# A change to a kernel

A Trainium2 kernel in raw Bass. Each change is traced through the code before it is run; then its result is given, and at the end why.

## The inputs

From the reference program:

~~~python
D_MODEL = 1024
BATCH = 1
SEQ = 1024
DEPTH = 1
CHUNK = 64
GDN_DK = 128
GDN_DV = 128
GDN_HEADS = D_MODEL // GDN_DV
GDN_QK_W = GDN_HEADS * GDN_DK
GDN_V_W = GDN_HEADS * GDN_DV
GDN_CONV = 4
GDN_CONV_W = 2 * GDN_QK_W + GDN_V_W
L2_EPS = 1e-6
RMS_EPS = 1e-6
SWA_HEAD_DIM = 64
SWA_Q_HEADS = D_MODEL // SWA_HEAD_DIM
SWA_KV_HEADS = 2
SWA_GROUP = SWA_Q_HEADS // SWA_KV_HEADS
SWA_Q_W = SWA_Q_HEADS * SWA_HEAD_DIM
SWA_KV_W = SWA_KV_HEADS * SWA_HEAD_DIM
WINDOW = 128
WIN_CHUNKS = WINDOW // CHUNK
N_BUCKETS = 32
MAX_DISTANCE = 128
PROJ_SIZES = (GDN_CONV_W, GDN_V_W, GDN_HEADS, GDN_HEADS, SWA_Q_W, SWA_KV_W, SWA_KV_W, D_MODEL, D_MODEL)
PROJ_WIDTH = sum(PROJ_SIZES)
N_GROUPS = 4
EXPERTS_PER_GROUP = 8
N_EXPERTS = N_GROUPS * EXPERTS_PER_GROUP
TOP_K = 2
EXPERT_FF = D_MODEL // 2
EXPERT_BLOCK = 256
LN_EPS = 1e-5
DEEPNORM_ALPHA = (2 * DEPTH) ** 0.25
DEEPNORM_BETA = (8 * DEPTH) ** -0.25
kernel_name = 'hybrid_gdn_swa_sink_hmoe_deepnorm_block'
~~~

The reference program's inputs, by name, type and shape:

~~~text
x: float32 [1, 1024, 1024]
c: float32 [1, 1024]
ln_in_g: float32 [1024]
ln_in_b: float32 [1024]
rel_bias: float32 [32, 16]
w_ada: float32 [1, 1024, 6144]
b_ada: float32 [1, 6144]
w_in: float32 [1, 1024, 7440]
conv_w: float32 [1, 4, 3072]
a_log: float32 [1, 8]
dt_bias: float32 [1, 8]
gdn_norm_w: float32 [1, 128]
sinks: float32 [1, 16]
w_out: float32 [1, 1024, 1024]
ln1_g: float32 [1, 1024]
ln1_b: float32 [1, 1024]
w_group: float32 [1, 1024, 4]
b_group: float32 [1, 4]
w_router: float32 [1, 1024, 32]
b_router: float32 [1, 32]
w_gate: float32 [1, 32, 1024, 512]
w_up: float32 [1, 32, 1024, 512]
w_down: float32 [1, 32, 512, 1024]
ln2_g: float32 [1, 1024]
ln2_b: float32 [1, 1024]
~~~

## The kernel

This version passes the check below. Parts that the changes do not touch are left out, as marked.

~~~python
from contextlib import ExitStack
import numpy as np
import concourse.bass as bass
from concourse import mybir
F32 = mybir.dt.float32
F16 = mybir.dt.float16
U32 = mybir.dt.uint32
I32 = mybir.dt.int32
ALU = mybir.AluOpType
ACT = mybir.ActivationFunctionType
X = mybir.AxisListType.X
P = 128
D = 1024
T = 1024
KC = D // P
TC = T // P
CHUNK = 64
H = 8
QH = 16
DH = 64
KEYS = 3 * CHUNK
# ... lines 22 to 27 left out
NB = 2 * T // P + E
# ... lines 29 to 32 left out
W_SCALE = 64.0
# ... lines 34 to 38 left out
for _name, _w in (("ident", P), ("ones", P), ("cum", P), ("chunk_ones", P), ("half", 2 * P), ("ident_chunk", CHUNK), ("mask_t", CHUNK),
# ... lines 40 to 57 left out
def constants():
# ... lines 59 to 68 left out
    put("half", np.concatenate([(i < CHUNK) * np.ones((1, P)), (i >= CHUNK) * np.ones((1, P))], 1))
# ... lines 70 to 78 left out
    put("token", n // 2 * P + n % 2 * T + i + 1.0)
# ... lines 80 to 91 left out
    def settle(self):
        self.eng.wait_ge(self.sem, self.base + self.n)
# ... lines 94 to 130 left out
def split_dense_high(nc, m, act, i, quarter=None):
    n = WIDE if i == 0 else 2 * P
    ks, done = (slice(0, KC), 4) if quarter is None else (slice(2 * quarter, 2 * quarter + 2), 1)
    act.wait_ge(m.w_in[i % 2], (i // 2 + 1) * 16 + (16 if i % 2 == 0 else 0))
    nc.scalar.activation(m.w16[:, i % 2, 0, ks, 0:n], m.w_ring[:, i % 2, ks, 0:n], ACT.Identity, scale=W_SCALE).then_inc(m.w_hi, done)
def split_dense_low(nc, m, dve, i, quarter=None):
    n = WIDE if i == 0 else 2 * P
    ks, done = (slice(0, KC), 4) if quarter is None else (slice(2 * quarter, 2 * quarter + 2), 1)
    dve.wait_ge(m.w_hi, 4 * i + (4 if quarter is None else quarter + 1))
    nc.vector.scalar_tensor_tensor(m.w16[:, i % 2, 1, ks, 0:n], m.w_ring[:, i % 2, ks, 0:n], W_SCALE, m.w16[:, i % 2, 0, ks, 0:n],
                                   ALU.mult, ALU.subtract).then_inc(m.w_lo, done)
# ... lines 142 to 145 left out
def split_gates_high(nc, m, act, n, js=slice(0, 3)):
    act.wait_ge(m.gate_in[n % 2], (n // 2 + 1) * 48)
    nc.scalar.activation(m.gate16[n % 2][:, js, 0], m.gate_ring[n % 2][:, js], ACT.Identity, scale=W_SCALE).then_inc(m.gate_hi, js.stop - js.start)
def split_gates_low(nc, m, dve, n, js=slice(0, 3)):
# ... lines 150 to 152 left out
def gate_products(nc, m, pe, n, j, first, end):
    for i in range(first, end):
        half, t = i // (3 * KC), i % (3 * KC)
        k, (wp, up) = t // 3, PASSES[t % 3]
        last = pe.matmul(m.ps[:, 2 * j + half, :], m.gate16[n % 2][:, j, wp, k, :], m.u[:, up, k, half * 512:half * 512 + 512],
# ... lines 158 to 160 left out
def prepare(nc, m, a):
# ... lines 162 to 164 left out
    with ExitStack() as ctx:
# ... lines 166 to 172 left out
        shift = m.sb("ln_minus_mean_rstd", [P, TC], ctx=ctx)
        stats = m.sb("ln_stats", [P, TC, 2, 6], ctx=ctx)
        std = m.sb("ln_std", [P, TC], ctx=ctx)
        eps = m.sb("ln_eps", [P, 1], ctx=ctx)
        sig_c = m.sb("sigmoid_c", [P, KC], ctx=ctx)
        one_sc = m.sb("one_plus_scale", [P, KC], ctx=ctx)
        u32 = m.sb("u_float32", [P, 4, 512], ctx=ctx)
        rel = m.sb("rel_bias", [BUCKETS, QH], ctx=ctx)
        rel_rows = m.sb("bias_by_distance", [QH, 320], ctx=ctx)
        mv, rstd = m.ln_mv, m.ln_rstd
        table_in, rest_in, vecs_in, small_in, x_in = m.sem("table_in"), m.sem("table_rest_in"), m.sem("vecs_in"), m.sem("small_in"), [m.sem(f"x_in{c}") for c in range(4)]
        wada_in = [m.sem(f"w_ada_in{n}") for n in range(len(GROUPED))]
        vecs_t, vecs_ok, sig_ok, silu_ok, ada_mm, part_ok, cols_mm = (m.sem(n) for n in (
            "vecs_transposed", "vecs_ready", "sig_c_ready", "silu_c_ready", "ada_summed", "ada_partial_ready", "ada_columns"))
        row_ok = [m.sem(f"ada_row_ready{n}") for n in range(2)]
        shift_ok = m.sem("ln_shift_ready")
        var_ok, std_ok, z_ok, ada_ok, zt = m.sem("var_ready"), m.sem("std_ready"), m.sem("z_ready"), m.sem("ada_ready"), m.sem("z_transposed")
        u32_even, u32_odd, hi_ok, ut_ok = m.sem("u_float32_even"), m.sem("u_float32_odd"), m.sem("u_high_ready"), m.sem("ut_ready")
        rel_in, bias_mm, bias_rows = m.sem("rel_bias_in"), m.sem("bias_rows_summed"), m.sem("bias_rows_copied")
        dve_p = m.sem("dve_steps_prepare")
        ps = m.ps
        w_view = a["w_ada"][0].rearrange("(k p) n -> p k n", p=P)
        x_view = a["x"][0].rearrange("(c p) d -> p c d", p=P)
        block = ctx.enter_context(nc.Block())
        @block.sync
        def _(sp):
# ... lines 199 to 209 stand in the diff
            load_dense(m, a, sp, 1)
            sp.wait_ge(bias_rows, 1)
            sp.dma_start(m.bias_dram.rearrange("i h x -> h i x"), rel_rows[:].rearrange("h (o x) -> h o x", o=1).to_broadcast([QH, COPIES, 320])
                         ).then_inc(m.bias_out, 16)
            sp.wait_ge(small_in, 16)
            sp.wait_ge(m.bias_out, 16)
        @block.tensor
        def _(pe):
# ... lines 218 to 223 left out
                pe.wait_ge(wada_in[k // 2 if k < 6 else k - 3], 16)
                for n in range(ON_TENSOR):
                    last = pe.matmul(ps[0:1, ROW[n], :], m.silu_c[:, k:k + 1], wada[:, k, n * 512:(n + 1) * 512], start=(k == 0), stop=(k == KC - 1))
                    if k == KC - 1:
                        last.then_inc(ada_mm, 1)
            def columns(n):
                pe.wait_ge(row_ok[n], 1)
                for j in range(4 * n, 4 * n + 4):
# ... lines 232 to 245 stand in the diff
                for t, (wp, up) in enumerate(PASSES):
                    last = pe.matmul(ps[:, half, :], m.w16[:, 0, wp, k, 0:P], m.u[:, up, k, half * 512:half * 512 + 512],
                                     start=(k == 0 and t == 0), stop=(k == KC - 1 and t == 2))
                if k == KC - 1:
                    last.then_inc(m.k_mm, 1)
# ... lines 251 to 267 stand in the diff
                if n == 8:
                    pe.wait_ge(rel_in, 16)
                    pe.wait_ge(rest_in, 16)
                    pe.matmul(ps[0:QH, 7, 0:320], rel[:], m.const("one_hot", BUCKETS), start=True, stop=True).then_inc(bias_mm, 1)
            for n in range(2 * KC - 4, 2 * KC):
                keys(n)
        @block.scalar
# ... lines 275 to 302 stand in the diff
            step(nc.vector.memset(eps[:], LN_EPS))
            dve.wait_ge(vecs_t, 1)
# ... lines 305 to 322 stand in the diff
                if k == 0:
                    last = nc.vector.tensor_scalar(part[:], piece, m.silu_c[:, 0:1], None, ALU.mult)
                else:
                    step.settle()
                    last = nc.vector.scalar_tensor_tensor(part[:], piece, m.silu_c[:, k:k + 1], part[:], ALU.mult, ALU.add)
                if k < KC - 1:
                    step(last)
            last.then_inc(part_ok, 1)
            dve.wait_ge(ada_mm, 2)
            nc.vector.tensor_copy(ada_row[:, 512:D], ps[0:1, ROW[1], :]).then_inc(row_ok[1], 1)
            dve.wait_ge(cols_mm, 1 + ON_TENSOR)
            step(nc.vector.tensor_tensor(ada[:], ps[:, 6, 0:2 * KC], m.vecs[:, 8:8 + 2 * KC], ALU.add))
            step.settle()
            step(nc.vector.tensor_scalar(one_sc[:], ada[:, KC:2 * KC], 1.0, None, ALU.add))
            step.settle()
            step(nc.vector.tensor_tensor(m.mod[:, 0, :], one_sc[:], m.vec("ln_in_g"), ALU.mult))
            step(nc.vector.tensor_tensor(m.mod[:, 1, :], one_sc[:], m.vec("ln_in_b"), ALU.mult))
# ... lines 340 to 359 stand in the diff
def attention(nc, m, a):
    QUADS = QH // 4
    STEPS = QUADS * TC
    DENSE = 3 * TC
    PER_UNIT = 14
    ENDS = {(3 * KC * (j + 1) - 1) // PER_UNIT: j for j in range(4)}
    SPLIT_AT = {first + q: (i, q) for i, first in ((3, 1), (4, TC), (5, 2 * TC), (6, 3 * TC)) for q in range(4)}
    with ExitStack() as ctx:
        w16 = m.w16
        qt = m.sb("q_transposed", [P, KC, T], ctx=ctx)
        kt = m.sb("k_transposed", [P, 2, CHUNK + T], ctx=ctx)
        vtok = m.sb("v_tokens", [P, TC + 1, P], ctx=ctx)
        bias = m.sb("bias", [P, QH, KEYS], ctx=ctx)
# ... lines 373 to 384 left out
        ps, sinks = m.ps, m.small[:, 16:32]
        place = lambda t: (t // TC, t % TC)
        side_rows = [slice(0, DH), slice(DH, P)]
        block = ctx.enter_context(nc.Block())
        @block.sync
        def _(sp):
            sp.wait_ge(m.bias_out, 16)
            for i in range(P // COPIES):
                sp.dma_start(bias[i * COPIES:(i + 1) * COPIES], bass.AP(tensor=m.bias_dram.tensor, offset=127 - i * COPIES,
# ... lines 394 to 398 left out
        def _(pe):
            def q_unit(n, first, end):
                j, half = n // 2, n % 2
# ... lines 402 to 409 left out
                for t in range(first, end):
                    k, (wp, up) = t // 3, PASSES[t % 3]
                    last = pe.matmul(ps[:, bank, :], w16[:, i % 2, wp, k, (j % 2) * P:(j % 2 + 1) * P],
                                     m.u[:, up, k, half * 512:half * 512 + 512], start=(t == 0), stop=(t == 3 * KC - 1))
# ... lines 414 to 440 left out
            def turn(t):
                pe.wait_ge(p_ok, t + 1)
                if t >= 1:
                    pe.wait_ge(pt_ok, t)
                for h in range(4):
                    for s in range(2):
                        at = (h % 2) * 2 * P + s * P
                        last = pe.transpose(ps[:, 4 + h // 2, at:at + P], pr[:, t % 2, h, s * P:(s + 1) * P], m.const("ident"))
                last.then_inc(p_t, 1)
# ... lines 450 to 472 left out
            for t in range(STEPS + 2):
# ... lines 474 to 478 left out
                if 1 <= t <= STEPS:
                    turn(t - 1)
                dense(t, 1)
        @block.scalar
        def _(act):
# ... lines 484 to 489 left out
            def keys(half):
                to = slice(CHUNK + half * 512, CHUNK + half * 512 + 512)
                act.wait_ge(k_mm, half + 1)
                nc.scalar.activation(kt[:, 0, to], ps[:, half, :], ACT.Identity, scale=1.0 / W_SCALE)
                for side in range(2):
                    last = nc.scalar.activation(kt[side_rows[side], 1, to], ps[side_rows[1 - side], half, :], ACT.Identity, scale=1.0 / W_SCALE)
                last.then_inc(k_ok, 1)
            def query(n):
                j, half = n // 2, n % 2
                bank = 4 + n if n < 4 else 2 + n % 2
                act.wait_ge(q_mm, n + 1)
                nc.scalar.activation(qt[:, j, half * 512:half * 512 + 512], ps[:, bank, :], ACT.Identity,
                                     scale=DH ** -0.5 / W_SCALE).then_inc(q_ok, 1)
            def exponentials(t):
                act.wait_ge(max_ok, t + 1)
                for h in range(4):
                    nc.scalar.activation(sp_[:, t % 2, h, :], sp_[:, t % 2, h, :], ACT.Exp, bias=neg_max[:, t % 2, h:h + 1],
                                         accum_out=sums[:, t % 2, h:h + 1])
                nc.scalar.activation(sink_exp[:, t % 2, :], sink_arg[:, t % 2, :], ACT.Exp).then_inc(exps, 1)
            def turn(t):
                act.wait_ge(p_t, t + 1)
                if t >= 2:
                    act.wait_ge(y_mm, t - 1)
                for pair in range(2):
                    last = nc.scalar.activation(pt[:, t % 2, 2 * pair:2 * pair + 2], ps[:, 4 + pair, :].rearrange("p (h s q) -> p h s q", h=2, s=2),
                                                ACT.Identity)
                last.then_inc(pt_ok, 1)
# ... lines 517 to 522 left out
            for t in range(STEPS + 1):
                if t < STEPS:
                    exponentials(t)
                if t >= 1:
                    turn(t - 1)
# ... lines 528 to 532 left out
        def _(dve):
            step = Steps(dve, dve_p)
            def mask(t):
# ... lines 536 to 542 left out
                for h in range(4):
                    at = (h // 2) * KEYS
                    last = nc.vector.tensor_tensor_reduce(out=sp_[:, t % 2, h, first:], in0=ps[:, h % 2, at + first:at + KEYS],
                                                          in1=bias[:, 4 * qd + h, first:], scale=1.0, scalar=-BIG, op0=ALU.add, op1=ALU.max,
# ... lines 547 to 552 left out
            def normalise(t):
# ... lines 554 to 557 left out
                step(nc.vector.reciprocal(r, r))
# ... lines 559 to 574 left out
            for c in range(TC):
                if c == 4:
                    split_dense_low(nc, m, dve, 1)
# ... lines 578 to 580 left out
            split_dense_low(nc, m, dve, 2)
            dve.wait_ge(bias_in, P // COPIES * 16)
            step(nc.vector.tensor_tensor(bias[:], bias[:], m.const("window").rearrange("p (o j) -> p o j", o=1).to_broadcast([P, QH, KEYS]), ALU.add))
            step.settle()
            for t in range(STEPS + 2):
# ... lines 586 to 591 left out
                if t in SPLIT_AT:
                    split_dense_low(nc, m, dve, *SPLIT_AT[t])
def project(nc, m, a):
# ... lines 595 to 600 left out
    with ExitStack() as ctx:
# ... lines 602 to 606 left out
        ssq = m.sb("k_square_sums", [1, T], ctx=ctx)
# ... lines 608 to 612 left out
        spare = m.early_work[:, 2 * (4 + T):]
# ... lines 614 to 618 left out
        eps = m.sb("norm_eps", [P, 1], ctx=ctx)
        tab, egl = m.tab, m.egl
        G, GC, NBETA, EKD, BG, BETA = range(6)
        ssq_in, ssq_t, root_ok, xa, beta_ok, ea_ok, y_ok, g_ok, sums_mm, exp_ok, tab_ok, gc_t, gc_row_ok, gc_out, eps_ok, late_out = (m.sem("scalars_" + n) for n in (
            "square_sums_in", "square_sums_turned", "roots", "softplus_arguments", "beta", "exp_a", "softplus_exps", "decays", "decay_sums", "exps",
            "decays_summed", "decays_turned", "decay_rows", "decay_rows_stored", "eps", "last_pieces_stored"))
        rows_in, z_in, z_ok, z_out = m.sem("ln_in_rows_in"), [m.sem("z_in0"), m.sem("z_in1")], m.sem("residual_ready"), [m.sem("residual_stored0"), m.sem("residual_stored1")]
        z_view = a["x"][0].rearrange("(c p) d -> p c d", p=P)
        res_view = m.res_dram.rearrange("(c p) d -> p c d", p=P)
        mm, copied, tap_ok, conv_ok, silu_ok, sq_ok, ssq_mm, ssq_ok, zeroed, dve_p = (m.sem(n) for n in (
# ... lines 629 to 631 left out
        m.conv_ok, m.silu_ok, m.late_out = conv_ok, silu_ok, late_out
        stored = [[m.sem(f"qkv_stored{side}{b}") for b in range(2)] for side in range(2)]
        ada_out, ssq_out, yb_out = [m.sem("ada_late_stored0"), m.sem("ada_late_stored1")], [m.sem("square_sums_stored0"), m.sem("square_sums_stored1")], m.sem("attention_stored")
        ps = m.ps
# ... lines 636 to 642 left out
        def _(sp):
# ... lines 644 to 681 left out
            for b in range(2):
                sp.wait_ge(silu_ok, 2 * POOLED + b + 1)
# ... lines 684 to 693 left out
            for half, rows_of in enumerate((slice(0, CHUNK), slice(CHUNK, P))):
# ... lines 695 to 702 left out
        def _(pe):
            def products(p):
                pe.wait_ge(m.w_lo, 4 * (FIRST + p + 1))
                for b in range(2):
                    if p >= 1:
                        pe.wait_ge(copied, p * 2 + b - 1)
                    for half in range(2):
                        for n in range(3 * KC):
                            k, (i, j) = n // 3, PASSES[n % 3]
                            last = pe.matmul(ps[:, 2 * b + half, :], w16[:, (FIRST + p) % 2, i, k, b * P:(b + 1) * P],
                                             m.u[:, j, k, half * 512:half * 512 + 512], start=(n == 0), stop=(n == 3 * KC - 1))
                    last.then_inc(mm, 1)
            def extras(p):
                if p in KEYED:
# ... lines 717 to 719 left out
                    for b in range(2):
                        for half in range(2):
                            last = pe.matmul(ps[0:1, 4 + 2 * b + half, :], m.const("ones")[:, 0:1], sq[:, b, half * 512:half * 512 + 512],
# ... lines 723 to 735 left out
                if p == 8:
                    pe.wait_ge(g_ok, 1)
                    for n, lhs in enumerate((m.const("cum"), m.const("chunk_ones"), m.const("half")[:, 0:P], m.const("half")[:, P:])):
# ... lines 739 to 752 left out
        def _(act):
# ... lines 754 to 757 left out
            def copy_out(p):
                for b in range(2):
# ... lines 760 to 762 left out
                    nc.scalar.activation(raw[:, b, 4:].rearrange("p (h t) -> p h t", h=2), ps[:, 2 * b:2 * b + 2, :],
                                         ACT.Identity, scale=1.0 / W_SCALE).then_inc(copied, 1)
                    act.wait_ge(copied, p * 2 + b + 1)
                    if p >= 1:
                        act.wait_ge(silu_ok, p * 2 + b - 1)
                    n = p * 2 + b
                    nc.scalar.activation(acc[:, b, :], raw[:, b, 4:4 + T], ACT.Identity, scale=conv[:, 3, n:n + 1]).then_inc(tap_ok, 1)
            def silus(p):
                for b in range(2):
# ... lines 772 to 774 left out
                    nc.scalar.activation(silu[:, p % 2, b, :], acc[:, b, :], ACT.Silu).then_inc(silu_ok, 1)
                if p in KEYED:
                    act.wait_ge(silu_ok, p * 2 + 2)
# ... lines 778 to 782 left out
            def sums(p):
                n = p - KEYED[0]
                act.wait_ge(ssq_mm, n + 1)
                for b in range(2):
                    if 2 * n + b >= 1:
                        act.wait_ge(ssq_out[1 - b], (n + b) * 16)
                    nc.scalar.activation(ssq[:].rearrange("p (h t) -> p h t", h=2), ps[0:1, 4 + 2 * b:6 + 2 * b, :], ACT.Identity
                                         ).then_inc(ssq_ok, 1)
            for p in range(PAIRS):
# ... lines 792 to 796 left out
                if p == 10:
                    act.wait_ge(gc_t, 1)
                    nc.scalar.activation(gc_rows[:, 1, :], ps[0:TC * H, 5, 0:P], ACT.Exp)
                    nc.scalar.activation(gc_rows[:, 0, :], ps[0:TC * H, 5, 0:P], ACT.Identity).then_inc(gc_row_ok, 1)
# ... lines 801 to 808 left out
                if p == 6:
                    act.wait_ge(xa, 2)
                    nc.scalar.activation(sc[:, 2], sc[:, 1], ACT.Exp, scale=-1.0).then_inc(y_ok, 1)
                if p == 10:
                    act.wait_ge(ssq_t, 1)
                    act.wait_ge(eps_ok, 1)
                    nc.scalar.activation(inv[:, 0], ps[:, 6, 0:TC * H].rearrange("p (h c) -> p c h", h=H), ACT.Sqrt, bias=eps[:, 0:1]).then_inc(root_ok, 1)
        @block.vector
        def _(dve):
            step = Steps(dve, dve_p)
            nc.vector.memset(raw[:, :, 0:4], 0.0).then_inc(zeroed, 1)
            def split_low(p):
                split_dense_low(nc, m, dve, FIRST + p)
            def convolve(p):
                for b in range(2):
                    n = p * 2 + b
                    dve.wait_ge(tap_ok, n + 1)
                    for t in range(3):
                        last = nc.vector.scalar_tensor_tensor(acc[:, b, :], raw[:, b, 1 + t:1 + t + T], conv[:, t, n:n + 1],
# ... lines 828 to 849 left out
            def log_decays():
# ... lines 851 to 853 left out
                step(nc.vector.reciprocal(sc[:, 3], sc[:, 3]))
# ... lines 855 to 880 left out
            def key_scalars():
                dve.wait_ge(root_ok, 1)
                step(nc.vector.reciprocal(inv[:, 0], inv[:, 0]))
# ... lines 884 to 896 left out
            def residual(c):
# ... lines 898 to 901 left out
                for h in range(2):
# ... lines 903 to 907 left out
                    nc.vector.tensor_tensor(z[:, h, :], z[:, h, :], rows[:, 1, h * 512:h * 512 + 512], ALU.add).then_inc(z_ok, 1)
            for p in range(PAIRS):
# ... lines 910 to 923 left out
                if p == 5:
                    nc.vector.memset(eps[:], NORM_EPS).then_inc(eps_ok, 1)
# ... lines 926 to 931 left out
        def _(pool):
            for p in range(POOLED):
                if 2 <= p < 2 + TC:
                    for h in range(2):
                        pool.wait_ge(z_ok, 2 * (p - 2) + h + 1)
# ... lines 937 to 946 left out
                for b in range(2):
                    n = p * 2 + b
                    pool.wait_ge(silu_ok, n + 1)
# ... lines 950 to 957 left out
def delta_rule(nc, m, a):
    with ExitStack() as ctx:
# ... lines 960 to 976 left out
        S = lambda name: sems[name]
# ... lines 978 to 984 left out
        ps = m.ps
        rows = [slice(0, CHUNK), slice(CHUNK, P)]
        ps4 = lambda b: ps[:, b, :].rearrange("p (h t) -> p h t", h=4)
        ps8 = lambda b: ps[:, b, :].rearrange("p (h t) -> p h t", h=H)
        part4 = lambda b, half: ps[:, b, half * 256:half * 256 + 256].rearrange("p (h t) -> p h t", h=4)
        heads = lambda g: slice(4 * g, 4 * g + 4)
        at8 = lambda h: slice(h * CHUNK, (h + 1) * CHUNK)
        at4 = lambda h, half=0: slice(half * 256 + (h % 4) * CHUNK, half * 256 + (h % 4 + 1) * CHUNK)
        wide4 = lambda h: slice((h % 4) * P, (h % 4 + 1) * P)
        qkv = m.qkv_dram.rearrange("n p t -> p n t")
        gc_view = m.gc_dram.rearrange("(c h) x t -> c h x t", c=TC)
        col = lambda c, j, hs=slice(0, H): tab[:, c, j, hs].rearrange("p (h o) -> p h o", o=1)
# ... lines 997 to 1001 left out
        def _(sp):
# ... lines 1003 to 1019 left out
            for b in range(2):
                sp.wait_ge(m.silu_ok, 2 * LAST_PAIR + b + 1)
# ... lines 1022 to 1032 left out
        def _(pe):
# ... lines 1034 to 1058 left out
            def turn(c):
                pe.wait_ge(S("t0_ok"), c + 1)
                if c >= 1:
                    pe.wait_ge(S("n_ok"), c * 10)
                for g in range(2):
                    for h in range(4 * g, 4 * g + 4):
                        for r in rows:
                            last = pe.matmul(ps[r, g, at4(h)], t_[r, h, :], m.const("ident_chunk")[r, :], start=True, stop=True)
                    last.then_inc(S("tt_mm"), 1)
# ... lines 1068 to 1135 left out
            for c in range(TC):
# ... lines 1137 to 1139 left out
                turn(c)
# ... lines 1141 to 1170 left out
        def _(act):
# ... lines 1172 to 1175 left out
            def solutions(c):
                act.wait_ge(S("u_mm"), c + 1)
                for g in range(2):
                    last = nc.scalar.activation(u[:, heads(g), :], ps4(4 + g), ACT.Identity)
                last.then_inc(S("u_ok"), 1)
                act.wait_ge(S("w_mm"), c + 1)
                for s in range(2):
                    last = nc.scalar.activation(wq[:, s, :, rows[s]], ps8(6 + s), ACT.Identity)
                last.then_inc(S("w_ok"), 1)
            def turn(c):
                for g in range(2):
                    act.wait_ge(S("tt_mm"), c * 2 + g + 1)
                    nc.scalar.activation(tt[:, heads(g), :], part4(g, 0), ACT.Identity).then_inc(S("tt0_ok"), 1)
            def level(c, k):
                for g in range(2):
                    act.wait_ge(S("n_mm"), c * 10 + 2 * (k - 1) + g + 1)
                    nc.scalar.activation(nsb[:, heads(g), :], part4(g, 0), ACT.Identity).then_inc(S("n_ok"), 1)
            def token_rows(c):
                for n, (dst, b, signal) in enumerate(((vt, 4, "v_ok"), (kt, 6, "k_ok"))):
# ... lines 1195 to 1197 left out
                    for g in range(2):
                        last = nc.scalar.activation(dst[:, heads(g), :], ps4(b + g), ACT.Identity)
                    last.then_inc(S(signal), 1)
            def output_rows(c, s):
                r = rows[1 - s]
                act.wait_ge(S("o_mm"), c * 2 + s + 1)
                nc.scalar.activation(orow[r].rearrange("p (b h) t -> p b (h t)", b=2), ps[r, 4 + 2 * s:6 + 2 * s, :], ACT.Identity
                                     ).then_inc(S("o_row_ok"), 1)
            def output(c):
                act.wait_ge(S("o_t"), c + 1)
                turned = ps[:, 6:8, :].rearrange("p b (h t) -> p (b h) t", h=4)
                for s in range(2):
                    last = nc.scalar.activation(m.o[:, :, c * P + s * CHUNK:c * P + (s + 1) * CHUNK], turned[:, :, rows[1 - s]], ACT.Identity)
                last.then_inc(S("o_ok"), 1)
            def last_rows(b):
                act.wait_ge(m.conv_ok, 2 * LAST_PAIR + b + 1)
                nc.scalar.activation(last_silu[:, b, :], acc[:, b, :], ACT.Silu).then_inc(m.silu_ok, 1)
            decays(0)
            for c in range(TC):
                if c >= 1:
                    solutions(c - 1)
                turn(c)
                for k in range(1, 5):
# ... lines 1221 to 1223 left out
                    if c == LAST - 1 and k < 4:
                        split_gates_high(nc, m, act, 0, slice(k - 1, k))
# ... lines 1226 to 1238 left out
        def _(dve):
# ... lines 1240 to 1299 left out
            def convolve_last(b, t):
                n = 2 * LAST_PAIR + b
                last = nc.vector.scalar_tensor_tensor(acc[:, b, :], raw[:, b, 1 + t:1 + t + T], conv[:, t, n:n + 1],
# ... lines 1303 to 1310 left out
            for c in range(TC):
# ... lines 1312 to 1318 left out
                if c == LAST - 1:
                    split_gates_low(nc, m, dve, 0, slice(0, 1))
# ... lines 1321 to 1327 left out
                if c == LAST - 1:
                    split_gates_low(nc, m, dve, 0, slice(1, 2))
# ... lines 1330 to 1334 left out
                if c == LAST - 1:
                    split_gates_low(nc, m, dve, 0, slice(2, 3))
# ... lines 1337 to 1370 left out
def merge(nc, m, a):
    LAST = H - 1
    with ExitStack() as ctx:
        m.gate_ring.append(m.sb("w_gates_ring1", [P, 3, KC, P], ctx=ctx))
        m.gate16.append(m.sb("w_gates_split1", [P, 3, 2, KC, P], F16, ctx=ctx))
        tiles = m.sb("attention_and_query_head", [P, 2, T], ctx=ctx)
        yb, qh = tiles[:, 0, :], tiles[:, 1, :]
        sq = m.sb("o_squares", [P, T], ctx=ctx)
        rms = m.sb("o_rms", [P, T], ctx=ctx)
        sig = m.sb("gate_sigmoids", [P, 3, T], ctx=ctx)
        part = m.sb("merged_part", [P, T], ctx=ctx)
# ... lines 1382 to 1388 left out
        stats = m.sb("ln1_stats", [P, 2, 6], ctx=ctx)
        mv = m.sb("ln1_mean_var", [P, 2], ctx=ctx)
        std = m.sb("ln1_std", [P, 1], ctx=ctx)
        rstd = m.sb("ln1_rstd", [P, 1], ctx=ctx)
# ... lines 1393 to 1399 left out
        squared, sq_ok, rms_mm, rms_ok, unit_ok, sig_ok, used, merged_ok, dve_p, eps_ok = (m.sem("merge_" + n) for n in (
            "squared", "squares", "rms_summed", "rms_ready", "unit_ready", "sigmoids", "gates_used", "ready", "dve_steps", "eps"))
        out_in, out_hi, out_lo = [m.sem(f"w_out_in{q}") for q in range(3)], m.sem("w_out_high_ready"), m.sem("w_out_low_ready")
        wr_in, y_mm, y_used, var_ok, std_ok, z1_ok, zt_mm, u2_ok, log_mm, log_ok, rows_in, z_free, u_ok, us_hi, us_lo = (m.sem("mix_" + n) for n in (
            "w_router_in", "summed", "used", "var_ready", "std_ready", "z1_ready", "u2_turned", "u2_turned_copied", "logits_summed", "logits_ready",
            "rows_in", "z_used", "u2_ready", "u2_high_ready", "u2_low_ready"))
        ps = m.ps
# ... lines 1407 to 1413 left out
        def out_ks(q):
            return slice(3 * q, min(3 * q + 3, KC))
# ... lines 1416 to 1460 left out
        def _(pe):
            def norms(n):
# ... lines 1463 to 1465 left out
                for half in range(2):
                    last = pe.matmul(ps[:, 6 + half, :], m.const("ones"), sq[:, half * 512:half * 512 + 512], start=True, stop=True)
# ... lines 1468 to 1477 left out
            def product(c, ks):
                if c >= 2:
                    pe.wait_ge(y_used, c - 1)
                for half in range(2):
                    for k in ks:
                        for wp, op in PASSES:
                            last = pe.matmul(ps[:, y_bank(c) + half, :], merged(k, op)[:, c * P:(c + 1) * P],
                                             m.w_out[:, wp, k, half * 512:half * 512 + 512], start=(k == 0 and wp == 0 and op == 0),
# ... lines 1486 to 1488 left out
            def turn(c):
                pe.wait_ge(u_ok, c + 1)
                if c >= 1:
                    pe.wait_ge(u2_ok, c)
                for k in range(KC):
                    last = pe.transpose(ps[:, 4 + k // 4, (k % 4) * P:(k % 4 + 1) * P], un[:, c % 2, k * P:(k + 1) * P], m.const("ident"))
                last.then_inc(zt_mm, 1)
# ... lines 1496 to 1509 left out
            for c in range(TC):
                if c < TC - 1:
                    product(c + 1, range(KC))
                turn(c)
# ... lines 1514 to 1517 left out
        def _(act):
            act.wait_ge(eps_ok, 1)
            def squares(n):
# ... lines 1521 to 1524 left out
                nc.scalar.activation(qh, qh, ACT.Square, scale=NORM_EPS ** 0.5 * P).then_inc(squared, 1)
            def roots(n):
                act.wait_ge(rms_mm, n + 1)
                if n >= 1:
                    act.wait_ge(unit_ok, n)
                nc.scalar.activation(halves(rms[:]), ps2(6), ACT.Sqrt, scale=1.0 / P, bias=rms_eps[:, 0:1]).then_inc(rms_ok, 1)
# ... lines 1531 to 1534 left out
            def sigmoids(n):
                for j in range(3):
                    if j == (2 if n == 0 else 1):
                        roots(n)
# ... lines 1539 to 1541 left out
                    nc.scalar.activation(halves(sig[:, j, :]), ps2(2 * j), ACT.Sigmoid, scale=1.0 / W_SCALE).then_inc(sig_ok, 1)
            def split_out_high(q):
                act.wait_ge(out_in[q], 16)
                nc.scalar.activation(m.w_out[:, 0, out_ks(q), :], out_piece(q), ACT.Identity, scale=W_SCALE).then_inc(out_hi, 1)
# ... lines 1546 to 1557 left out
            for c in range(TC):
                act.wait_ge(var_ok, c + 1)
                nc.scalar.activation(std[:], mv[:, 1:2], ACT.Sqrt, bias=ln_eps[:, 0:1]).then_inc(std_ok, 1)
# ... lines 1561 to 1563 left out
                nc.scalar.activation(us[:, c % 2, 0, :], un[:, c % 2, :], ACT.Identity).then_inc(us_hi, 1)
# ... lines 1565 to 1567 left out
                nc.scalar.activation(u2[:, c % 2].rearrange("p (h k) t -> p h (k t)", h=2), ps[:, 4:6, :], ACT.Identity).then_inc(u2_ok, 1)
        @block.vector
        def _(dve):
# ... lines 1571 to 1581 left out
            def gated(n):
                dve.wait_ge(rms_ok, n + 1)
                dve.wait_ge(sq_ok, n + 1)
                step(nc.vector.reciprocal(rms[:], rms[:]))
# ... lines 1586 to 1634 left out
            for c in range(TC):
# ... lines 1636 to 1643 left out
                for s in range(2):
                    step(nc.vector.bn_stats(stats[:, s, :], part[:, s * 512:(s + 1) * 512]))
                step.settle()
                nc.vector.bn_aggr(mv[:], stats[:]).then_inc(var_ok, 1)
                dve.wait_ge(std_ok, c + 1)
                step(nc.vector.reciprocal(rstd[:], std[:]))
                step.settle()
                nc.vector.tensor_scalar(m.z1[:, c, :], part[:], mv[:, 0:1], rstd[:, 0:1], ALU.subtract, ALU.mult).then_inc(z1_ok, 1)
# ... lines 1652 to 1666 left out
def route(nc, m, a):
    with ExitStack() as ctx:
# ... lines 1669 to 1694 left out
        ps = m.ps
# ... lines 1696 to 1728 left out
        def _(pool):
# ... lines 1730 to 1734 left out
            for s in range(2):
                pool.indirect_dma_start(m.xg[:, s].rearrange("p h d -> p (h d)"), None, m.u2_dram.rearrange("t h d -> t (h d)"),
                                        bass.IndirectOffsetOnAxis(ap=m.idx[:, s:s + 1], axis=0), bounds_check=T - 1, oob_is_err=False
                                        ).then_inc(m.x_in[s], 16)
# ... lines 1739 to 1830 left out
PIECES = tuple(kind + q for kind in KINDS for q in "01")
# ... lines 1832 to 1839 left out
def experts(nc, m, a, out):
    RING = 4
    HALF = KC // 2
    with ExitStack() as ctx:
        w16 = m.sb("w_gate_up_split", [P, 2, 2, KC, FF], F16, ctx=ctx)
        wd16 = m.sb("w_down_split", [P, 2, FF // P, D], F16, ctx=ctx)
        idx, xg, x_in = m.idx, m.xg, m.x_in
# ... lines 1847 to 1853 left out
        hi_ok, lo_ok, used = ({n: m.sem(f"moe_{n}_{what}") for n in PIECES} for what in ("high", "low", "used"))
        names = ("idx_ready row_ready x_turned x_hi x_lo silu hidden_summed hidden_hi hidden_ready hidden_turned hidden_copied y_ready").split()
        sems = {n: m.sem(f"moe_{n}") for n in names}
        S = lambda n: sems[n]
        y_stored = [m.sem("moe_y_stored0"), m.sem("moe_y_stored1")]
        sp_turns, pool_turns = m.sem("moe_sp_turns"), m.sem("moe_pool_turns")
        ps = m.ps
# ... lines 1861 to 1871 left out
        std = m.sb("ln2_std", [P, TC], ctx=ctx)
        rstd = m.sb("ln2_rstd", [P, TC], ctx=ctx)
        shift = m.sb("ln2_minus_mean_rstd", [P, TC], ctx=ctx)
        eps = m.sb("ln2_eps", [P, 1], ctx=ctx)
        mean_ok, std_ok, shift_ok, unit_ok, scaled_ok, added, sum_used, dve_p, act_p = (m.sem("combine_" + n) for n in (
# ... lines 1877 to 1939 left out
        def _(pool):
            def gather(i, s):
# ... lines 1942 to 1948 left out
                pool.indirect_dma_start(xg[:, s].rearrange("p h d -> p (h d)"), None, m.u2_dram.rearrange("t h d -> t (h d)"),
                                        bass.IndirectOffsetOnAxis(ap=idx[:, s:s + 1], axis=0), bounds_check=T - 1, oob_is_err=False
                                        ).then_inc(x_in[s], 16)
            def store(i, s):
# ... lines 1953 to 1961 left out
                pool.indirect_dma_start(m.y_dram, bass.IndirectOffsetOnAxis(ap=row[:, s:s + 1], axis=0), y[:, s, :], None,
                                        bounds_check=2 * T - 1, oob_is_err=False).then_inc(y_stored[s], 16)
# ... lines 1964 to 1977 left out
        def _(pe):
            def turn_x(i, s):
                n = i * 2 + s
                pe.wait_ge(x_in[s], (i + 1) * 16)
# ... lines 1982 to 2050 left out
        def _(act):
            def split_high(kind, i, s):
# ... lines 2053 to 2055 left out
                for q in "01":
# ... lines 2057 to 2059 left out
                    nc.scalar.activation(split(kind, 0, int(q)), staged(m, kind, int(q)), ACT.Identity, scale=W_SCALE).then_inc(hi_ok[kind + q], 1)
            def copy_x(i, s):
# ... lines 2062 to 2067 left out
                nc.scalar.activation(xt[:, s, 0].rearrange("p k t -> p (k t)"), half16(0), ACT.Identity).then_inc(S("x_hi"), 1)
# ... lines 2069 to 2077 left out
            def silu(i, s):
# ... lines 2079 to 2084 left out
                nc.scalar.activation(sg[:, s, :], ps[:, GU[s], :], ACT.Silu, scale=1.0 / W_SCALE).then_inc(S("silu"), 1)
            def hidden_high(i, s):
# ... lines 2087 to 2092 left out
                nc.scalar.activation(h16[:, s, 0, :], hid[:, s, :], ACT.Identity).then_inc(S("hidden_hi"), 1)
            def copy_hidden(i, s):
# ... lines 2095 to 2100 left out
                nc.scalar.activation(ht[:, s].rearrange("p h k t -> p (h k t)"), half16(GU[s]), ACT.Identity).then_inc(S("hidden_copied"), 1)
# ... lines 2102 to 2126 left out
            def moments(c):
                act.wait_ge(mean_ok, c + 1)
                nc.scalar.activation(square[:, c % 2, :], m.z1[:, c, :], ACT.Square, bias=mean[:, c:c + 1], accum_out=tot[:, 1, c:c + 1]).then_inc(act_p, 1)
                act.wait_ge(act_p, c + 1)
                nc.scalar.activation(std[:, c:c + 1], tot[:, 1, c:c + 1], ACT.Sqrt, scale=1.0 / D, bias=eps[:, 0:1]).then_inc(std_ok, 1)
            def unit(c):
                act.wait_ge(shift_ok, c + 1)
# ... lines 2134 to 2143 left out
        def _(dve):
            def split_low(kind, i, s, parts="01"):
                if not exists(i, s):
                    return
                for q in parts:
                    dve.wait_ge(hi_ok[kind + q], i * 2 + s + 1)
# ... lines 2150 to 2205 left out
            def scalars(c):
                dve.wait_ge(std_ok, c + 1)
                step(nc.vector.reciprocal(rstd[:, c:c + 1], std[:, c:c + 1]))
                step.settle()
                nc.vector.tensor_tensor(shift[:, c:c + 1], mean[:, c:c + 1], rstd[:, c:c + 1], ALU.mult).then_inc(shift_ok, 1)
            def scale(c):
# ... lines 2212 to 2223 left out
def build(nc, a, out):
    with ExitStack() as ctx:
        m = Memory(nc, ctx)
        m.ps = ctx.enter_context(nc.psum_tensor("ps", [P, 8, 512], F32))
# ... lines 2228 to 2245 left out
        with ExitStack() as mid:
# ... lines 2247 to 2249 left out
            m.silu_c = m.sb("silu_c", [P, KC], ctx=mid)
# ... lines 2251 to 2287 left out
            m.xg = late.enter_context(nc.sbuf_tensor("gathered", [P, 2, 2, D], F16, side="right"))
            m.idx = late.enter_context(nc.sbuf_tensor("slot_token_now", [P, 2], U32, side="right"))
            m.x_in = [nc.alloc_semaphore(name=f"moe_x_in{s}") for s in range(2)]
# ... lines 2291 to 2314 left out
~~~

## The check

Each version is built for the chip and then run in the instruction-level simulator with its race detector on. The run must end, and the outputs must be finite and agree with the reference within bounds. A version can fail by a data race, a semaphore race, a deadlock, NaN or inf, wrong values, a read of memory that it has not written, or a refusal by the build. The simulator fills memory that was never written with NaN and refuses most reads of bytes that still belong to an earlier tile. The race detector takes semaphore waits and drains, with what follows from them, as order. Queue order serves between TensorE's matmuls and transposes, except in the row-tile case below; on another engine it does not order a compute instruction's write after an earlier compute instruction's read, whatever the distance. It also counts as data races, when nothing orders them, two engines on one PSUM bank and 32-partition quadrant, reads included; two matmuls from different row tiles of one tiling mode into one bank and quadrant; and two Pool instructions in which different Q7 cores both read or both write the same 16 partitions, the cores being counted from each operand's start partition. A wait on an engine's compute instruction covers its earlier compute instructions. Most reads of SBUF or PSUM bytes last written under another tensor's name are refused, padding included.

## Change 1, to the kernel above

~~~diff
--- before.py
+++ after.py
@@ -199,11 +199,11 @@
             sp.dma_start(m.table[:, 0:2 * P], a["table"][:, 0:2 * P]).then_inc(table_in, 16)
             sp.dma_start(vec_rows[:], a["vectors"]).then_inc(vecs_in, 16)
             sp.dma_start(conv_rows[:], a["conv_rows"]).then_inc(vecs_in, 16)
-            for c in range(4):
-                sp.dma_start(x[:, 2 * c:2 * c + 2, :], x_view[:, 2 * c:2 * c + 2, :]).then_inc(x_in[c], 16)
             for n, ks in enumerate(GROUPED):
                 sp.dma_start(wada[:, ks[0]:ks[-1] + 1, :], w_view[:, ks[0]:ks[-1] + 1, 0:2 * D]).then_inc(wada_in[n], 16)
             load_dense(m, a, sp, 0)
+            for c in range(4):
+                sp.dma_start(x[:, 2 * c:2 * c + 2, :], x_view[:, 2 * c:2 * c + 2, :]).then_inc(x_in[c], 16)
             sp.dma_start(m.small[:], a["small"].to_broadcast([P, 72])).then_inc(small_in, 16)
             sp.dma_start(rel[:], a["rel_bias"]).then_inc(rel_in, 16)
             sp.dma_start(m.table[:, 2 * P:], a["table"][:, 2 * P:]).then_inc(rest_in, 16)
@@ -232,14 +232,16 @@
                     last = pe.transpose(ps[:, 6, j:j + 1], ada_row[0:1, j * P:(j + 1) * P], m.const("ident")[0:1, 0:1])
                 last.then_inc(cols_mm, 1)
             def turn(n):
-                k, half = n // 2, n % 2
+                k, half = n % KC, n // KC
+                if k == 0:
+                    pe.wait_ge(z_ok, 4 * (half + 1))
                 if n >= 4:
                     pe.wait_ge(hi_ok, n - 3)
                 for c in range(4):
                     last = pe.transpose(ps[:, 2 + n % 4, c * P:(c + 1) * P], x[:, 4 * half + c, k * P:(k + 1) * P], m.const("ident"))
                 last.then_inc(zt, 1)
             def keys(n):
-                k, half = n // 2, n % 2
+                k, half = n % KC, n // KC
                 if n == 0:
                     pe.wait_ge(m.w_lo, 4)
                 pe.wait_ge(ut_ok, n + 1)
@@ -251,17 +253,14 @@
             pe.wait_ge(silu_ok, 1)
             for k in range(KC):
                 ada(k)
-                if k == KC - 3:
-                    pe.wait_ge(z_ok, TC)
-                    for n in range(3):
-                        turn(n)
             pe.wait_ge(part_ok, 1)
             for j in range(KC):
                 last = pe.matmul(ps[:, 6, KC + j:KC + j + 1], part[:, j * P:(j + 1) * P], m.const("ones")[:, 0:1], start=True, stop=True)
             last.then_inc(cols_mm, 1)
             for n in range(ON_TENSOR):
                 columns(n)
-            turn(3)
+            for n in range(4):
+                turn(n)
             for n in range(4, 2 * KC):
                 turn(n)
                 keys(n - 4)
@@ -275,28 +274,34 @@
         def _(act):
             act.wait_ge(vecs_ok, 1)
             nc.scalar.activation(sig_c[:], m.vec("c"), ACT.Sigmoid).then_inc(sig_ok, 1)
-            act.wait_ge(var_ok, 1)
-            nc.scalar.activation(std[:], mv[:, :, 1], ACT.Sqrt, bias=eps[:, 0:1]).then_inc(std_ok, 1)
-            act.wait_ge(shift_ok, 1)
-            for c in range(TC):
-                nc.scalar.activation(x[:, c, :], x[:, c, :], ACT.Identity, scale=rstd[:, c:c + 1], bias=shift[:, c:c + 1]).then_inc(z_ok, 1)
+            def tokens(half):
+                cs = slice(4 * half, 4 * half + 4)
+                act.wait_ge(var_ok, half + 1)
+                nc.scalar.activation(std[:, cs], mv[:, cs, 1], ACT.Sqrt, bias=eps[:, 0:1]).then_inc(std_ok, 1)
+                act.wait_ge(shift_ok, half + 1)
+                for c in range(4 * half, 4 * half + 4):
+                    nc.scalar.activation(x[:, c, :], x[:, c, :], ACT.Identity, scale=rstd[:, c:c + 1], bias=shift[:, c:c + 1]).then_inc(z_ok, 1)
             act.wait_ge(ada_mm, 1)
             nc.scalar.copy(ada_row[:, 0:512], ps[0:1, ROW[0], :]).then_inc(row_ok[0], 1)
             split_dense_high(nc, m, act, 0)
+            tokens(0)
             act.wait_ge(ada_ok, 1)
             for n in range(2 * KC):
-                k, half = n // 2, n % 2
-                if half == 0:
+                k, half = n % KC, n // KC
+                cols = slice(half * 512, half * 512 + 512)
+                if n == 4:
+                    tokens(1)
+                if n % 2 == 0:
                     act.wait_ge(zt, n + 1)
                     if n >= 4:
                         act.wait_ge(ut_ok, n - 3)
                     nc.scalar.activation(u32[:, n % 4, :], ps[:, 2 + n % 4, :], ACT.Identity,
                                          scale=m.mod[:, 0, k:k + 1], bias=m.mod[:, 1, k:k + 1]).then_inc(u32_even, 1)
-                    nc.scalar.activation(m.u[:, 0, k, 0:512], ps[:, 2 + n % 4, :], ACT.Identity,
+                    nc.scalar.activation(m.u[:, 0, k, cols], ps[:, 2 + n % 4, :], ACT.Identity,
                                          scale=m.mod[:, 0, k:k + 1], bias=m.mod[:, 1, k:k + 1]).then_inc(hi_ok, 1)
                 else:
-                    act.wait_ge(u32_odd, k + 1)
-                    nc.scalar.copy(m.u[:, 0, k, 512:T], u32[:, n % 4, :]).then_inc(hi_ok, 1)
+                    act.wait_ge(u32_odd, n // 2 + 1)
+                    nc.scalar.copy(m.u[:, 0, k, cols], u32[:, n % 4, :]).then_inc(hi_ok, 1)
         @block.vector
         def _(dve):
             step = Steps(dve, dve_p)
@@ -305,18 +310,21 @@
             nc.vector.tensor_copy(m.vecs[:], ps[:, 0, 0:VEC_N + 96]).then_inc(vecs_ok, 1)
             dve.wait_ge(sig_ok, 1)
             nc.vector.tensor_tensor(m.silu_c[:], sig_c[:], m.vec("c"), ALU.mult).then_inc(silu_ok, 1)
-            for c in range(TC):
-                dve.wait_ge(x_in[c // 2], 16)
-                for s in range(2):
-                    step(nc.vector.bn_stats(stats[:, c, s, :], x[:, c, s * 512:(s + 1) * 512]))
-            step.settle()
-            for c in range(TC):
-                last = nc.vector.bn_aggr(mv[:, c, :], stats[:, c, :, :])
-            last.then_inc(var_ok, 1)
-            dve.wait_ge(std_ok, 1)
-            step(nc.vector.reciprocal(rstd[:], std[:]))
-            step.settle()
-            nc.vector.scalar_tensor_tensor(shift[:], mv[:, :, 0], -1.0, rstd[:], ALU.mult, ALU.mult).then_inc(shift_ok, 1)
+            def moments(half):
+                for c in range(4 * half, 4 * half + 4):
+                    dve.wait_ge(x_in[c // 2], 16)
+                    for s in range(2):
+                        step(nc.vector.bn_stats(stats[:, c, s, :], x[:, c, s * 512:(s + 1) * 512]))
+                step.settle()
+                for c in range(4 * half, 4 * half + 4):
+                    last = nc.vector.bn_aggr(mv[:, c, :], stats[:, c, :, :])
+                last.then_inc(var_ok, 1)
+            def shifts(half):
+                cs = slice(4 * half, 4 * half + 4)
+                dve.wait_ge(std_ok, half + 1)
+                step(nc.vector.reciprocal(rstd[:, cs], std[:, cs]))
+                step.settle()
+                nc.vector.scalar_tensor_tensor(shift[:, cs], mv[:, cs, 0], -1.0, rstd[:, cs], ALU.mult, ALU.mult).then_inc(shift_ok, 1)
             for k in range(KC):
                 dve.wait_ge(wada_in[k // 2 if k < 6 else k - 3], 16)
                 piece = wada[:, k, ON_TENSOR * 512:]
@@ -340,20 +348,23 @@
             step.settle()
             nc.vector.tensor_tensor(m.mod[:, 1, :], m.mod[:, 1, :], ada[:, 0:KC], ALU.add).then_inc(ada_ok, 1)
             dve.wait_ge(ada_ok, 1)
+            moments(0)
+            shifts(0)
+            split_dense_low(nc, m, dve, 0)
+            moments(1)
+            shifts(1)
             for n in range(2 * KC):
-                k, half = n // 2, n % 2
-                if half == 0:
+                k, half = n % KC, n // KC
+                if n % 2 == 0:
                     dve.wait_ge(zt, n + 2)
-                    nc.vector.tensor_scalar(u32[:, n % 4 + 1, :], ps[:, 3 + n % 4, :], m.mod[:, 0, k:k + 1], m.mod[:, 1, k:k + 1],
+                    nc.vector.tensor_scalar(u32[:, n % 4 + 1, :], ps[:, 3 + n % 4, :], m.mod[:, 0, k + 1:k + 2], m.mod[:, 1, k + 1:k + 2],
                                             ALU.mult, ALU.add).then_inc(u32_odd, 1)
-                    dve.wait_ge(u32_even, k + 1)
+                    dve.wait_ge(u32_even, n // 2 + 1)
                 else:
-                    dve.wait_ge(u32_odd, k + 1)
+                    dve.wait_ge(u32_odd, n // 2 + 1)
                 dve.wait_ge(hi_ok, n + 1)
                 nc.vector.tensor_tensor(m.u[:, 1, k, half * 512:half * 512 + 512], u32[:, n % 4, :], m.u[:, 0, k, half * 512:half * 512 + 512],
                                         ALU.subtract).then_inc(ut_ok, 1)
-                if n == 1:
-                    split_dense_low(nc, m, dve, 0)
                 if n == 9:
                     dve.wait_ge(bias_mm, 1)
                     nc.vector.tensor_copy(rel_rows[:], ps[0:QH, 7, 0:320]).then_inc(bias_rows, 1)
~~~

### Trace

1. The diff, hunk by hunk.
- SP: the four `x` loads (`x_in[0..3]`) move behind the `wada` loads and `load_dense(m, a, sp, 0)`.
- PE `turn` and `keys`: the unit order changes from `n // 2, n % 2` to `n % KC, n // KC`. `turn` gains `pe.wait_ge(z_ok, 4 * (half + 1))` at `k == 0`. Banks 2..5 are used by `turn`, banks 0..1 by `keys`.
- PE main: the `z_ok, TC` wait and turns 0..2 inside the `ada` loop go. Turns 0..3 follow `columns`.
- ACT: the normalisation becomes `tokens(half)` on `var_ok`, `std_ok`, `shift_ok` and `z_ok`. `tokens(0)` runs after `split_dense_high`, `tokens(1)` at `n == 4`.
- ACT loop: the parity test becomes `n % 2`, the columns become `cols`, and the odd wait becomes `n // 2 + 1`.
- DVE: `moments(half)` and `shifts(half)` are defined, and the whole-tile code is removed.
- DVE after `ada_ok`: `moments(0)`, `shifts(0)`, `split_dense_low(0)`, `moments(1)`, `shifts(1)`, then the loop with `k + 1` modulation columns. The low split inside the loop goes.

2. SP order. The `x` loads are plain DMAs to the same tile with one semaphore per pair of chunks. Their first reader is `bn_stats` after `dve.wait_ge(x_in[c // 2], 16)`; c = 0 takes `x_in[0]` and c = 7 takes `x_in[3]`. The ACT rewrite of `x` waits on `var_ok`, which follows those waits. The body of `load_dense` is left out; the call itself is unchanged. Nothing printed makes SP wait on ACT or DVE before the `x` loads.

3. Unit numbering. With KC = 8, n = 0 gives k 0, half 0; n = 7 gives k 7, half 0; n = 8 gives k 0, half 1; n = 15 gives k 7, half 1. In `keys`, bank `half` receives its start at k = 0 and its stop at k = 7, with 8 consecutive units per half, so `k_mm` rises after n = 7 and n = 15. The count of 2 matches `act.wait_ge(k_mm, half + 1)` in `attention`.

4. Modulation index. Does `m.mod[:, 0, k + 1:k + 2]` leave the tile? It runs only on even n, where k is at most 6, so k + 1 is at most 7. The unit n + 1 is in the same half, since 8 is even. The scalar belongs to the unit whose bank `3 + n % 4` is read.

5. PSUM sharing. Even n: ACT reads bank 2 or 4, and DVE reads bank 3 or 5. `turn(n)` for n >= 4 waits on `hi_ok` at n - 3, so unit n - 4 has been read. For an odd unit, `hi_ok` follows `act.wait_ge(u32_odd, n // 2 + 1)`, so the DVE read of that bank has ended. Turns 0..3 sit after `columns`, in banks 2..5, against bank 6 for the columns. The values of `ROW` are left out.

6. Statistics. `moments(0)` writes `mv` columns 0..3 after `step.settle()`; `last.then_inc(var_ok, 1)` covers the earlier `bn_aggr` writes, since a wait on an engine's compute instruction covers its earlier compute instructions. ACT then reads `mv[:, 0:4, 1]` after `var_ok` 1, and DVE may later write columns 4..7, which are disjoint. `shifts(0)` reads `std[:, 0:4]` after `std_ok` 1. The slices stay at fp32 alignment with all 128 partitions.

7. Waits up to `ada_ok`, run by hand. PE finishes `ada(7)` and raises `ada_mm` to `ON_TENSOR`. ACT copies row 0 (`row_ok[0]`), then runs the high split and raises `w_hi` to 4. DVE forms `part`, raises `part_ok`, and copies row 1. PE sums the columns, raising `cols_mm` to `1 + ON_TENSOR`. DVE finishes `m.mod` and raises `ada_ok` to 1. The removed PE wait on `z_ok, TC` no longer stands in this path, and ACT in `tokens(0)` does not block it, because `row_ok[0]` came earlier.

8. First half. DVE runs `moments(0)` and `var_ok` becomes 1. ACT in `tokens(0)` takes it, and `std_ok` becomes 1. DVE in `shifts(0)` takes it, and `shift_ok` becomes 1. ACT rewrites chunks 0..3, so `z_ok` becomes 4. PE passes `z_ok, 4` and performs turns 0..3, so `zt` becomes 4. ACT passes `ada_ok, 1` and starts n = 0: `zt` 1 is met, so `u32_even` is 1 and `hi_ok` is 1.

9. DVE meanwhile. `split_dense_low(nc, m, dve, 0)` waits for `w_hi` 4, which is met, and `w_lo` becomes 4. `moments(1)` reads chunks 4..7 and `var_ok` becomes 2. `shifts(1)` then starts with `dve.wait_ge(std_ok, half + 1)`, a wait for 2, while `std_ok` stands at 1. Which line supplies the second increment? It is the `Sqrt` activation in `tokens(1)`, and ACT calls that only under `if n == 4:`.

10. Can ACT reach n = 4? At n = 1 it takes the else branch: `act.wait_ge(u32_odd, n // 2 + 1)`, which is `u32_odd` >= 1. The printed increment of `u32_odd` is `.then_inc(u32_odd, 1)` on the DVE `tensor_scalar`, inside DVE's `for n in range(2 * KC)`, at n = 0. That loop stands after `shifts(1)` on the same DVE stream. The semaphore is created in `prepare` and starts its count there.

11. The cycle: DVE in `shifts(1)` needs `std_ok` 2 from ACT's `tokens(1)`. ACT needs `u32_odd` 1 from DVE's loop trip 0 before it leaves n = 1, and so never reaches n = 4. VectorE and ScalarE queues are strict FIFO in the Trainium skill's PSUM Partial Sum Buffer page, so neither stream can overtake its own wait. PE offers no release: `turn(4)` needs `hi_ok` 1 and can run, but `keys(0)` waits for `ut_ok` 1, raised only in the same DVE loop. PE raises neither of the two semaphores.

12. Remaining places. ACT reuse of `u32` slot 0 at n = 4 waits on `ut_ok` 1. DVE reuse of slot 1 at n = 4 waits on `zt` 6, hence `turn(5)` and its `hi_ok` 2, and follows DVE's own reading of that slot at n = 1; the direct ordering there is `u32_even` at n = 4, which comes after the write. That write is of DVE's own slot, and its earlier reader's `ut_ok` 2 is reached through `keys(0)` only for `ut_ok` 1 before `turn(5)`. This possible gap lies at a trip that is never reached.

13. Weighing. Every access before the block is ordered by steps 2, 6 and 8. The cycle of step 11 depends on no timing: it arises on every schedule with ACT at n = 1 and DVE at `shifts(1)`. The `u32` question of step 12 comes later and is moot. The forecast is that the run stops with ACT, DVE and PE waiting for ever.

Verdict before the run: it deadlocks (chance of passing: 2 in 100).

### Result

The version failed with a data race.

~~~text
RaceCondition: Single-core race (core 0)
READ(silu_c) without proper synchronization with prior op WRITE(silu_c) which is DVE instruction #3, but this READ is only synchronized with DVE instructions through #2.
Prior Instruction I-346 : DVE TensorTensor wait:S[sig_c_ready]>=1 out=[dt.float32@silu_c_set:[[8, 128], [1, 8]]] in=[dt.float32@sigmoid_c_set:[[8, 128], [1, 8]], dt.float32@vector_columns_set:[[185, 128], [1, 8]]] op=AluOpType.mult  update:S[silu_c_ready]++1
Current Instruction I-348 : DVE TensorScalarPtr wait:S[w_ada_in0]>=16 out=[dt.float32@ada_early_partial_set:[[1024, 128], [1, 1024]]] in=[dt.float32@w_ada_early_set+1024:[[16384, 128], [1, 1024]], dt.float32@silu_c_set:[[8, 128], [1, 1]]] op0=AluOpType.mult reverse0=False op1=AluOpType.bypass reverse1=False apply_transpose=False is_tensor_scalar_addr=False is_scalar_tensor_tensor=False is_tensor_tensor_scan=False negate_second_output=False  update:S[dve_steps_prepare]++1
~~~

## Trying a fix

I-346 is DVE instruction #3, the write of `silu_c`; I-348 is the k = 0 `tensor_scalar` that reads it. `sig_ok` follows `vecs_ok`, so it orders DVE only through #2, and `w_ada_in0` adds nothing. Before the change, `step.settle()` and the `std_ok` wait stood between the two. Moving that code behind `ada_ok` removed this cover. DVE must wait for its own `silu_ok` 1; right after the write, this covers all eight `part` trips. Behind the race stands the deadlock of steps 9 to 11: `shifts(1)` must move to trip 4, after `u32_odd` 2. The `u32` gap suspected in step 12 is closed: DVE's `u32_odd` waits at trips 3, 5 and 7 cover its slot reads at 1, 3 and 5.

~~~diff
--- before.py
+++ after.py
@@ -311,4 +311,5 @@
             dve.wait_ge(sig_ok, 1)
             nc.vector.tensor_tensor(m.silu_c[:], sig_c[:], m.vec("c"), ALU.mult).then_inc(silu_ok, 1)
+            dve.wait_ge(silu_ok, 1)
             def moments(half):
                 for c in range(4 * half, 4 * half + 4):
@@ -353,7 +354,8 @@
             split_dense_low(nc, m, dve, 0)
             moments(1)
-            shifts(1)
             for n in range(2 * KC):
                 k, half = n % KC, n // KC
+                if n == 4:
+                    shifts(1)
                 if n % 2 == 0:
                     dve.wait_ge(zt, n + 2)
~~~

The new wait orders I-346 before I-348. Trips 0 to 3 use only the first half, so ACT leaves n = 3 on `u32_odd` 2 and runs `tokens(1)`: `var_ok` 2 already stands, `std_ok` 2 releases DVE at trip 4, and `shift_ok` 2 gives `z_ok` 8 for `turn(8)`. No count changes. The remaining risk is a left-out line, such as one in `load_dense`; a pass is likely. Chance of passing: 85 in 100.

The patched version passed the check.

The pass confirms that the patched order is complete for the simulator; it was not run on a chip. The `silu_ok` wait cures the reported race. Moving `shifts(1)` breaks the cycle found by hand, but no run tested either hunk alone. Trip 4 is not the only place for it: trip 2 has already raised `u32_odd` to 2, so the head of trip 3 would break the cycle too. The new order still normalises by halves; it gives up only forming the second half's shifts ahead of DVE's loop. No further place to mend shows in the printed code.

## Why change 1 failed

The rule is the check's: outside TensorE, queue order does not make an earlier write safe to read; a wait or a drain must cover it. Until the change, the settle after `bn_stats` covered the `silu_c` write, since it waited on later DVE instructions.

A chip would be exposed too. The Trainium skill's VectorE: DVE Perf Modes page reports a per-partition scalar written by the preceding DVE op being read stale when no semaphore intervenes, and says the DRAIN does not prevent it. A late `w_ada` load could hide that by delay, but would not order it. Harm on a chip was not run.

The trace in hindsight. The forecast was wrong about which failure comes first. Step 7 says only "DVE forms `part`" and never checks who wrote its scalar `m.silu_c[:, 0:1]`. Step 1 records the whole-tile code as removed, but no step lists the waits that left with it. Setting `.then_inc(silu_ok, 1)` beside the next DVE compute instruction, with no `silu_ok` or `dve_p` wait between them, would have shown the race. Step 13's "Every access before the block is ordered" is therefore false.

The cycle of steps 9 to 11 follows from the code, but no run reached it: the race is met earlier.

Step 12's possible gap on `u32` slot 1 does not exist, since DVE's wait at n = 3 already covers its read at n = 1.

To carry over. When a block is moved out from between two accesses of the same bytes, at least one of them a write, on the stream of one engine other than TensorE, list the waits and drains that leave with it. Then check that some wait or drain still covers the earlier access, above all where a VectorE instruction reads a per-partition scalar that the one before it wrote.
